# A change to a kernel

A Trainium2 kernel in raw Bass. Each change is traced through the code before it is run; then its result is given, and at the end why.

## The inputs

From the reference program:

~~~python
D_MODEL = 1024
BATCH = 1
SEQ = 512
DEPTH = 1
RWKV_WIDTH = 512
HEAD_DIM = 64
N_HEADS = RWKV_WIDTH // HEAD_DIM
CONV_WIDTH = D_MODEL - RWKV_WIDTH
CONV_KERNEL = 31
CONV_PAD = CONV_KERNEL // 2
DECAY_LORA = 64
ICLR_LORA = 64
GATE_LORA = 160
N_DIR = 2
D_FF = 2816
LN_EPS = 1e-5
GN_EPS = 64e-5
NORM_EPS = 1e-12
DEEPNORM_ALPHA = (2.0 * DEPTH) ** 0.25
DEEPNORM_BETA = (8.0 * DEPTH) ** -0.25
SHIFT_COLS = 3 * RWKV_WIDTH + N_DIR * DECAY_LORA + N_DIR * ICLR_LORA + GATE_LORA
IN_COLS = SHIFT_COLS + 2 * CONV_WIDTH
RWKV_SPLITS = (RWKV_WIDTH, 2 * RWKV_WIDTH, 3 * RWKV_WIDTH,
               3 * RWKV_WIDTH + N_DIR * DECAY_LORA,
               3 * RWKV_WIDTH + N_DIR * DECAY_LORA + N_DIR * ICLR_LORA)
kernel_name = "hybrid_rwkv7_conformer_conv_deepnorm_encoder"
~~~

The reference program's inputs, by name, type and shape:

~~~text
x: float32 [1, 512, 1024]
ffn1_w_in: float32 [1, 1024, 5632]
ffn1_w_out: float32 [1, 2816, 1024]
w_in: float32 [1, 1024, 2976]
mu_prev: float32 [1, 1952]
mu_next: float32 [1, 1952]
w0: float32 [1, 2, 512]
w2: float32 [1, 2, 64, 512]
a0: float32 [1, 2, 512]
a2: float32 [1, 2, 64, 512]
g2: float32 [1, 160, 512]
k_k: float32 [1, 512]
k_a: float32 [1, 512]
r_k: float32 [1, 8, 64]
lnx_g: float32 [1, 512]
lnx_b: float32 [1, 512]
conv_dw: float32 [1, 31, 512]
conv_b: float32 [1, 512]
conv_ln_g: float32 [1, 512]
conv_ln_b: float32 [1, 512]
w_out: float32 [1, 1024, 1024]
ffn2_w_in: float32 [1, 1024, 5632]
ffn2_w_out: float32 [1, 2816, 1024]
ln1_g: float32 [1, 1024]
ln1_b: float32 [1, 1024]
ln2_g: float32 [1, 1024]
ln2_b: float32 [1, 1024]
ln3_g: float32 [1, 1024]
ln3_b: float32 [1, 1024]
~~~

## The kernel

This version passes the check below. Parts that the changes do not touch are left out, as marked.

~~~python
from contextlib import ExitStack
import math
import concourse.bass as bass
from concourse import mybir
F32 = mybir.dt.float32
F32R = mybir.dt.float32r
F16 = mybir.dt.float16
U8 = mybir.dt.uint8
ALU = mybir.AluOpType
ACT = mybir.ActivationFunctionType
P = 128
SEQ = 512
# ... lines 13 to 16 left out
TAPS = 31
PAD = TAPS // 2
KT = D_MODEL // P
FT = D_FF // P
JT = WIDTH // P
# ... lines 22 to 44 left out
def param_columns():
    at, col = {}, 0
    for name, n in (("ln1_g", KT), ("ln1_b", KT), ("ln2_g", KT), ("ln2_b", KT), ("ln3_g", KT), ("ln3_b", KT),
                    ("mu_prev", 16), ("mu_next", 16), ("w0", 2 * JT), ("a0", 2 * JT), ("k_k", JT), ("k_a", JT),
                    ("r_k", JT), ("lnx_g", JT), ("lnx_b", JT), ("conv_dw", TAPS * JT), ("conv_b", JT),
                    ("conv_ln_g", JT), ("conv_ln_b", JT)):
        at[name] = col
        col += n
    return at, col
PAR, N_PAR = param_columns()
MU = {("r", j): j for j in range(4)} | {("k", j): 4 + j for j in range(4)} | {("v", j): 8 + j for j in range(4)}
MU |= {("wd", 0): 12, ("ad", 0): 13, ("gd", 0): 14, ("gd", 1): 15}
def encoder_block(nc, x_t, weights, params, lora, gate_tail, ident_c, head_ones_c, tri_c, level_c, out_t):
    spill = nc.dram_tensor("x1_spill", (P, KT * SEQ), F32, kind="Internal").ap()
    with ExitStack() as ctx:
        def sb(name, cols, dt=F32):
            return ctx.enter_context(nc.sbuf_tensor(name, [P, cols], dt))
        def sem(name):
            return ctx.enter_context(nc.semaphore(name))
        par = sb("par", N_PAR)
# ... lines 65 to 75 left out
        def at(name, offset, cols, dt=F32):
            return nc.alloc_sbuf_tensor_at(name, [P, cols], dt, offset=base + offset)
        raw = [at(f"w_raw{s}", 4096 * s, 1024) for s in range(2)]
        w_hi = [at(f"w_hi{s}", 8192 + 4096 * s, 1024, F32R) for s in range(2)]
        w_lo = [at(f"w_lo{s}", 16384 + 4096 * s, 1024, F32R) for s in range(2)]
        x_hi = at("x_hi", 24576, KT * SEQ, F32R)
        x_lo = at("x_lo", 40960, KT * SEQ, F32R)
        x32 = at("x32", 57344, KT * SEQ)
        h_hi = at("h_hi", 73728, FT * SEQ, F32R)
        h_lo = at("h_lo", 118784, FT * SEQ, F32R)
        sig = at("sig", 163840, 2 * SEQ)
        h_raw = at("h_raw", 167936, 2 * SEQ)
        y_ln = at("y_ln", 73728, KT * SEQ)
        sq_ln = at("sq_ln", 90112, KT * SEQ)
        x_back = at("x_back", 114688, KT * SEQ)
        std = at("std", 197120, SEQ)
        rstd = at("rstd", 199168, SEQ)
        level_f = at("level_f", 180736, 2 * LEVELS * P)
        ULEN = SEQ + 2 * PAD
        k_t = at("k_t", 57344, JT * SEQ)
        r_t = at("r_t", 65536, JT * SEQ)
        kk_t = at("kk_t", 73728, JT * SEQ)
        qr = at("qr", 81920, 2 * JT * 2 * SEQ)
        b_m = at("b_m", 114688, 2 * JT * SEQ)
        k_m = at("k_m", 131072, 2 * JT * SEQ)
        v_t = at("v_t", 147456, JT * SEQ)
        u_t = at("u_t", 155648, JT * ULEN)
        wag_t = at("wag_t", 164352, 4 * SEQ)
        lora_s = at("lora_s", 172544, 4 * 512)
        tmp = at("tmp", 180736, 10 * SEQ)
        fac = at("fac", 201216, 2 * JT * (NC - 1))
        tt_i = at("tt_i", 8192, 2 * 4 * P, F16)
        at_r = at("at_r", 10240, 2 * 4 * P, F16)
        x_i = at("x_i", 12288, 2 * 4 * P, F16)
        y_i = at("y_i", 14336, 2 * 4 * P, F16)
        r_i = at("r_i", 16384, 2 * 4 * P, F16)
        x_f = at("x_f", 20480, 2 * 4 * P)
        a_t = at("a_t", 24576, 2 * 2 * 4 * 512)
        inv = at("inv", 57344, 2 * 2 * 4 * P)
        y_t = at("y_t", 65536, JT * SEQ)
        b_tok = at("b_tok", 77824, 4 * P)
        k_tok = at("k_tok", 79872, 4 * P)
        state = at("state", 164352, 8 * P)
        s_new = at("s_new", 172544, 4 * P)
        v_tok = at("v_tok", 180736, NC * WIDTH)
        conv_t = at("conv_t", 188928, JT * SEQ)
        w_c = at("w_c", 197120, 8 * HEAD)
        u_c = at("u_c", 199168, 8 * HEAD)
        cn_std = at("cn_std_t", 131072, 2 * SEQ)
        cn_t = at("cn_t", 135168, JT * SEQ)
        conv_lo = at("conv_lo", 188928, JT * SEQ, F32R)
        gate_t = at("gate_t", 155648, JT * SEQ)
        gn_sq_t = at("gn_sq_t", 81920, JT * SEQ)
        gn_std_t = at("gn_std_t", 98304, JT * SEQ)
        assert base + 201312 <= nc.sbuf_usable_end, (base, nc.sbuf_usable_end)
        ps = [ctx.enter_context(nc.psum_tensor(f"bank{i}", [P, 512], F32)) for i in range(8)]
        def ch(t, j, n=1):
            return t[:, j * SEQ:(j + n) * SEQ]
        def col(name, j=0):
            return par[:, PAR[name] + j:PAR[name] + j + 1]
        consts_loaded = sem("consts_loaded")
        x_loaded = [sem(f"x_loaded{k}") for k in range(KT // 2)]
        lora_loaded = sem("lora_loaded")
        raw_landed = [sem(f"raw_landed{s}") for s in range(2)]
        hi_ready = sem("hi_ready")
        lo_ready = sem("lo_ready")
        weights_used = sem("weights_used")
        pairs_free = sem("pairs_free")
        sig_ready = sem("sig_ready")
        gated = sem("gated")
        h_high = sem("h_high")
        h_ready = sem("h_ready")
        x_high = sem("x_high")
        x_low = sem("x_low")
        ln_in = sem("ln_in")
        ln_sum = sem("ln_sum")
        ln_centered = sem("ln_centered")
        ln_squared = sem("ln_squared")
        ln_var = sem("ln_var")
        ln_std = sem("ln_std")
        ln_rstd = sem("ln_rstd")
        ln_norm = sem("ln_norm")
        ln_out = sem("ln_out")
        ones_set = sem("ones_set")
        eps_set = sem("eps_set")
        own_set = sem("own_set")
# ... lines 162 to 167 stand in the diff
        proj_part = sem("proj_part")
        vec = sem("vec")
        act_own = sem("act_own")
        tile_done = sem("tile_done")
        conv_done = sem("conv_done")
        cn_sum, cn_cent, cn_sq, cn_var, cn_root, cn_norm, cn_z, cn_sig, conv_out = (
            sem(n) for n in ("cn_sum", "cn_cent", "cn_sq", "cn_var", "cn_root", "cn_norm", "cn_z", "cn_sig", "conv_out"))
        kk_in, kk_sq, kk_ss, kk_norm, kk_ready = (sem(n) for n in ("kk_in", "kk_sq", "kk_ss", "kk_norm", "kk_ready"))
        act_in, lora_mm, lora_act, gate_mm, gate_out = (
            sem(n) for n in ("act_in", "lora_mm", "lora_act", "gate_mm", "gate_out"))
        cum_ready, exp_ready, mult_ready, prep_done, fac_in, fac_ready = (
            sem(n) for n in ("cum_ready", "exp_ready", "mult_ready", "prep_done", "fac_in", "fac_ready"))
        bonus_in, bonus_mm, bonus_out, vtok_mm, vtok_out = (
            sem(n) for n in ("bonus_in", "bonus_mm", "bonus_out", "vtok_mm", "vtok_out"))
        prod_mm, ring_free, prod_out = sem("prod_mm"), [sem("ring_free0"), sem("ring_free1")], sem("prod_out")
        at_ready, xf_ready, nw_mm, r_ready, z_mm, in_mm, inv_ready = (
            [sem(f"{n}{d}") for d in range(2)] for n in ("at_ready", "xf_ready", "nw_mm", "r_ready", "z_mm", "in_mm", "inv_ready"))
        lx_mm, t_ready, xn_mm, x_ready, yn_mm, y_ready = (
            [sem(f"{n}{d}") for d in range(2)] for n in ("lx_mm", "t_ready", "xn_mm", "x_ready", "yn_mm", "y_ready"))
        tok_mm, tok_out, w_mm, w_out_s, u_mm, u_out, y_mm, y_out, s_mm, s_sum, s_out = (
            sem(n) for n in ("tok_mm", "tok_out", "w_mm", "w_out_s", "u_mm", "u_out", "y_mm", "y_out", "s_mm",
                             "s_sum", "s_out"))
        gn_sum, gn_cent, gn_sq, gn_var, gn_std, gn_norm, gn_z, mix_high, mix_low, mix_in = (
            sem(n) for n in ("gn_sum", "gn_cent", "gn_sq", "gn_var", "gn_std", "gn_norm", "gn_z", "mix_high",
                             "mix_low", "mix_in"))
        stored = sem("stored")
        block = ctx.enter_context(nc.Block())
        turns = [(n, half) for n in range(NC) for half in range(2)]
        schedule = [("product", 0, p) for p in range(8)] + [("operand", 0, d) for d in range(2)]
        for i in range(len(turns) + 1):
            stages = [(what, i, m) for m in range(LEVELS) for what in ("ax", "xy")] + [("residual", i), ("second", i),
                                                                                      ("inverse", i)]
            fill = [("w", i - 1), ("u", i - 1), ("tokens", i - 1)] + [("y", i - 1, p) for p in range(4)] \
                if i else [("values", j) for j in range(JT)] + [("bonus", j) for j in range(JT - 1)]
            ahead = [("product", i + 1, p) for p in range(8)] if i + 1 < len(turns) else [("nothing",)] * 8
            fill += ahead[:2] + [("state", i - 1) if i else ("bonus", JT - 1)] + ahead[2:] + [("nothing",)]
            if i == len(turns) - 1:
                side = [[("conv_sum",)], [], [("conv_var",)], [], [("conv_root", 0), ("conv_root", 1)],
                        [("conv_root", 2), ("conv_root", 3)], []]
                side = [[f] + more for f, more in zip(fill, side)]
                side += [[("conv_norm", j), ("gate", j)] for j in range(JT)]
                side += [[("conv_swish",), ("head_sum", 0), ("head_sum", 1)], [("head_var", 0), ("conv_high", 0)],
                         [("head_var", 1), ("conv_high", 1)], [("head_root", 0), ("conv_high", 2)],
                         [("head_root", 1), ("conv_high", 3)], [("conv_low",)]]
                for before, stage in zip(side, stages):
                    schedule += before + [stage]
            elif i == len(turns):
                schedule += [("w", i - 1), ("head_gate", 0), ("u", i - 1), ("head_gate", 1), ("mix_weights", 0)]
                schedule += fill[3:7] + [("mix_weights", 1)]
                schedule += [(what, j) for what in ("head_sum", "head_var") for j in (2, 3)]
                schedule += [("head_split", 0), ("head_split", 1), ("head_root", 2), ("mix_weights", 2),
                             ("head_gate", 2), ("head_split", 2), ("head_root", 3), ("mix_weights", 3),
                             ("head_gate", 3), ("head_split", 3)]
                schedule += [("mix_weights", k) for k in range(4, KT + 2)]
            else:
                for before, stage in zip(fill, stages):
                    schedule += [before, stage]
                    if stage == ("ax", i, LEVELS - 1):
                        schedule += [("operand", i + 1, 0)]
                    if stage[0] == "inverse":
                        schedule += [("operand", i + 1, 1)]
        ring_use, uses = {}, 0
        for what, *which in schedule:
            count = {"product": 1, "conv_sum": 1, "conv_var": 1, "gate": 1, "head_sum": 1, "head_var": 1}.get(what, 0)
            if what == "tokens" and turns[which[0]][0] < NC - 1:
                count = 2
            for k in range(count):
                ring_use[(what, *which, k)] = (uses % 2, uses // 2)
# ... lines 236 to 241 stand in the diff
            return (half * 2 + d) * 4 + u
        def prod(half, d, u, what):
            c0 = unit(half, d, u) * 512 + {"qb": 0, "rb": 128, "qk": 256, "rk": 384}[what]
            return a_t[:, c0:c0 + 128]
        @block.sync
        def _(sp):
            for s in range(2):
                sp.dma_start(raw[s][:, :], weights[s]).then_inc(raw_landed[s], 16)
            for k in range(0, KT, 2):
                sp.dma_start(ch(x32, k, 2), x_t[:, k * SEQ:(k + 2) * SEQ]).then_inc(x_loaded[k // 2], 16)
            sp.dma_start(par[:, :], params).then_inc(consts_loaded, 16)
            sp.dma_start(ident[:, :], ident_c).then_inc(consts_loaded, 16)
            sp.dma_start(head_ones[:, :], head_ones_c).then_inc(consts_loaded, 16)
            sp.dma_start(tri[:, :], tri_c).then_inc(consts_loaded, 16)
            sp.dma_start(level_f[:, :], level_c).then_inc(consts_loaded, 16)
            with sp.Fori(1, N_ITEMS // 2) as t:
                for s in range(2):
                    g = t * 2
                    sp.wait_ge(hi_ready, g + (s - 1))
                    sp.wait_ge(lo_ready, g + (s - 1))
                    sp.dma_start(raw[s][:, :], weights[bass.ds(g + s, 1), :, :].rearrange("a p n -> (a p) n"))\
                        .then_inc(raw_landed[s], 16)
            for k in range(KT):
                sp.wait_ge(ln_out, 2 * KT + k + 1)
                sp.dma_start(out_t[:, k * SEQ:(k + 1) * SEQ], ch(x32, k)).then_inc(stored, 16)
            sp.wait_ge(stored, 16 * KT)
        @block.gpsimd
        def _(pool):
            pool.memset(ones[:, :], 1.0).then_inc(ones_set, 1)
            pool.wait_ge(ln_out, KT)
            pool.dma_start(spill, x32[:, :]).then_inc(spilled, 16)
            pool.wait_ge(weights_used, 2 + PROJ_IN)
            for j in range(JT):
                pool.memset(u_t[:, j * ULEN:j * ULEN + PAD], 0.0).then_inc(pads_set, 1)
# ... lines 276 to 281 stand in the diff
            pool.wait_ge(reloaded, 16)
        @block.tensor
        def _(pe):
            pe.sem_inc(weights_used, 2)
            pe.sem_inc(pairs_free, 2)
            for b in range(PROJ_BANKS):
                pe.sem_inc(proj_free[b], 1)
            def three(bank, s, k, high, low, start, stop):
                wh, wl = w_hi[s][:, k * P:(k + 1) * P], w_lo[s][:, k * P:(k + 1) * P]
                pe.matmul(bank[:, :], wh, high, start=start, stop=False)
                pe.matmul(bank[:, :], wh, low, start=False, stop=False)
                return pe.matmul(bank[:, :], wl, high, start=False, stop=stop)
            def up_pair(g, bank0, bank1, n_x):
                lag = 3
                pe.wait_ge(hi_ready, g + 2)
                pe.wait_ge(lo_ready, g + 2)
                for i in range(KT + lag):
                    for s, k, bank in ((0, i, bank0), (1, i - lag, bank1)):
                        if 0 <= k < KT:
                            if s == 0:
                                pe.wait_ge(x_low, KT * n_x + k + 1)
                            last = three(bank, s, k, ch(x_hi, k), ch(x_lo, k), k == 0, k == KT - 1)
                            if k == KT - 1:
                                last.then_inc(weights_used, 1)
            def up_tile(g, s, bank, n_x):
                pe.wait_ge(hi_ready, g + 1)
                pe.wait_ge(lo_ready, g + 1)
                for k in range(KT):
                    pe.wait_ge(x_low, KT * n_x + k + 1)
                    last = three(bank, s, k, ch(x_hi, k), ch(x_lo, k), k == 0, k == KT - 1)
                last.then_inc(weights_used, 1)
            def down_tile(g, s, f, high, low, first, last_one, order=range(KT), banks_read={}):
                pe.wait_ge(hi_ready, g + 1)
                pe.wait_ge(lo_ready, g + 1)
                for d in order:
                    if d in banks_read:
                        pe.wait_ge(*banks_read[d])
                    last = three(ps[d], s, d, high[:, bass.ds(f * SEQ, SEQ)], low[:, bass.ds(f * SEQ, SEQ)],
# ... lines 320 to 357 left out
            def lora(j):
                if j == 0:
                    pe.wait_ge(lora_loaded, 32)
                    pe.wait_ge(tile_done, 2)
# ... lines 362 to 386 left out
            def values(j):
                if j == 0:
                    pe.wait_ge(lora_act, 4 * 4)
                    pe.wait_ge(tile_done, 16)
# ... lines 391 to 407 left out
            def product(i, p):
                n, half = turns[i]
                if i < 2 and p == 0:
                    pe.wait_ge(prep_done, JT * (i + 1))
# ... lines 412 to 536 left out
                for d in range(2):
                    pe.wait_ge(inv_ready[d], i + 1)
                for d in range(2):
                    for u in range(4):
                        c0 = unit(half, d, u) * P
                        last = pe.matmul(ps[6][:, head_at(d, u)], inv[:, c0:c0 + P], w_c[:, head_at(d, u)],
                                         start=True, stop=True)
                last.then_inc(u_mm, 1)
            def run_y(i, p):
                n, half = turns[i]
                if p == 0:
                    pe.wait_ge(u_out, i + 1)
                    if i:
                        pe.wait_ge(s_sum, i) if turns[i - 1][0] < NC - 1 else pe.wait_ge(y_out, 2 * i)
                d, jj = pairs[p]
                if n:
                    pe.matmul(ps[7][:, pair_at(d, jj)], state_of(half, d, jj), qr_of(i, d, jj, 1),
                              start=True, stop=True)
                for u in (2 * jj, 2 * jj + 1):
                    o = ps[7][head_rows[u % 2], pair_at(d, jj)]
                    pe.matmul(o, u_c[:, head_at(d, u)], prod(half, d, u, "rb"), start=n == 0, stop=False,
                              skip_group_check=True)
                    last = pe.matmul(o, v_of(i, d, u), prod(half, d, u, "rk"), start=False, stop=True,
                                     skip_group_check=True)
                if p == len(pairs) - 1:
                    last.then_inc(y_mm, 1)
            def run_state(i):
                n, half = turns[i]
                if n == NC - 1:
                    return
                pe.wait_ge(tok_out, 2 * (i + 1))
                pe.wait_ge(y_out, 2 * (i + 1))
                for d, jj in pairs:
                    o, t = ps[7][:, pair_at(d, jj)], pair_at(d, jj)
                    pe.matmul(o, b_tok[:, t], u_c[:, t], start=True, stop=False)
                    last = pe.matmul(o, k_tok[:, t], v_of(i, d, 2 * jj, 2), start=False, stop=True)
                last.then_inc(s_mm, 1)
# ... lines 574 to 580 stand in the diff
                bank = ring("conv_var")
                for j in range(JT):
                    pe.wait_ge(cn_sq, j + 1)
                    last = pe.matmul(bank[:, :], ones[:, :], ch(cn_t, j), start=j == 0, stop=j == JT - 1)
                last.then_inc(cn_var, 1)
            def gate(j):
                bank = ring("gate", j)
                pe.matmul(bank[:, :], lora_s[:, 1024 + j * P:1024 + (j + 1) * P], ch(wag_t, 2), start=True, stop=False)
                pe.matmul(bank[:, :], lora_s[0:32, 1536 + j * P:1536 + (j + 1) * P], wag_t[0:32, 3 * SEQ:4 * SEQ],
                          start=False, stop=True).then_inc(gate_mm, 1)
            def head_sum(j):
                bank = ring("head_sum", j)
                pe.wait_ge(y_out, 2 * (len(turns) - 1 + j // 2))
                pe.matmul(bank[:, :], head_ones[:, :], ch(y_t, j), start=True, stop=True).then_inc(gn_sum, 1)
            def head_var(j):
                bank = ring("head_var", j)
                pe.wait_ge(gn_sq, j + 1)
                pe.matmul(bank[:, :], head_ones[:, :], ch(gn_sq_t, j), start=True, stop=True).then_inc(gn_var, 1)
            steps = {"values": values, "bonus": bonus, "product": product, "ax": ax_stage, "xy": xy_stage,
                     "residual": residual, "second": second, "inverse": inverse, "tokens": tokens, "w": run_w,
                     "u": run_u, "y": run_y, "state": run_state, "conv_sum": conv_sum, "conv_var": conv_var,
                     "gate": gate, "head_sum": head_sum, "head_var": head_var}
            for what, *which in schedule:
                if what in steps:
                    steps[what](*which)
            pe.wait_ge(inv_ready[0], len(turns))
            pe.wait_ge(inv_ready[1], len(turns))
            for i in range(KT):
                if i < JT:
                    pe.wait_ge(mix_low, i + 1)
                    down_tile(MIX_OUT + i, i % 2, i, x_hi[:, JT * SEQ:], conv_lo, i == 0, False,
                              order=(2, 3, 4, 5, 6, 7, 0, 1),
                              banks_read={b: (ring_free[b], (uses + 1 - b) // 2) for b in range(2)} if i == 0 else {})
                else:
                    pe.wait_ge(mix_low, i + 1)
                    down_tile(MIX_OUT + i, i % 2, i - JT, x_hi, x_lo, False, i == KT - 1)
            layer_sums(1)
# ... lines 618 to 620 left out
        def _(act):
# ... lines 622 to 639 left out
            def norm(n):
# ... lines 641 to 646 left out
                for k in range(KT):
                    act.wait_ge(ln_norm, KT * n + k + 1)
                    gain = dict(scale=col(f"ln{n + 1}_g", k), bias=col(f"ln{n + 1}_b", k))
# ... lines 650 to 661 left out
            def decay_tanh():
                act.wait_ge(tile_done, 1)
# ... lines 664 to 670 left out
            def rates(j):
                if j:
                    act.wait_ge(prep_done, 2 * j)
                else:
                    act.wait_ge(kk_ready, JT)
                    act.wait_ge(tile_done, 2 + JT + 2)
                    act.activation(ch(wag_t, 2, 2), ch(wag_t, 2, 2), ACT.Sigmoid).then_inc(act_in, 1)
                for d in range(2):
                    act.wait_ge(lora_mm, 4 * j + 2 * d + 1)
                    act.activation(ch(tmp, 5 * d), ps[4 + 2 * d][:, :], ACT.Sigmoid, bias=col("w0", d * JT + j))\
                        .then_inc(lora_act, 1)
                    act.wait_ge(lora_mm, 4 * j + 2 * d + 2)
                    act.activation(ch(tmp, 5 * d + 1), ps[5 + 2 * d][:, :], ACT.Sigmoid, bias=col("a0", d * JT + j))\
                        .then_inc(lora_act, 1)
                    act.wait_ge(lora_act, 4 * j + 2 * d + 2)
                    act.activation(ch(tmp, 5 * d + 2), ch(tmp, 5 * d + 1), ACT.Identity, scale=col("k_a", j),
# ... lines 687 to 699 left out
            for q, (what, j) in enumerate(PROJ):
# ... lines 701 to 704 left out
                if what == "conv_gate":
                    act.activation(u_t[:, j * ULEN + PAD:j * ULEN + PAD + SEQ], bank[:, :], ACT.Sigmoid)\
# ... lines 707 to 724 left out
            def values(j):
                if j == 0:
                    act.wait_ge(prep_done, 2 * JT)
# ... lines 728 to 773 left out
                    act.wait_ge(tok_out, 2 * i + t + 1)
                    act.sem_inc(ring_free[b], 1)
            def run_w(i):
                act.wait_ge(w_mm, i + 1)
                act.activation(w_c[:, :], ps[6][:, :], ACT.Copy).then_inc(w_out_s, 1)
            def run_u(i):
                act.wait_ge(u_mm, i + 1)
                act.activation(u_c[:, :], ps[6][:, :], ACT.Copy).then_inc(u_out, 1)
            def conv_sum():
                for j in range(JT):
                    act.wait_ge(cn_cent, j + 1)
                    act.activation(ch(cn_t, j), ch(conv_t, j), ACT.Square).then_inc(cn_sq, 1)
            def conv_var():
                b = ring_use[("conv_var", 0)][0]
                act.wait_ge(cn_var, 1)
                act.activation(ch(cn_std, 0), ps[b][:, :], ACT.Sqrt, scale=1.0 / WIDTH, bias=eps[1][:, :])\
                    .then_inc(cn_root, 1)
                act.wait_ge(cn_root, 1)
                act.sem_inc(ring_free[b], 1)
            def conv_norm(j):
                act.wait_ge(cn_norm, j + 1)
                act.activation(ch(conv_t, j), ch(conv_t, j), ACT.Identity, scale=col("conv_ln_g", j),
                               bias=col("conv_ln_b", j)).then_inc(cn_z, 1)
                act.wait_ge(cn_z, j + 1)
                act.activation(ch(cn_t, j), ch(conv_t, j), ACT.Sigmoid).then_inc(cn_sig, 1)
            def conv_high(j):
                act.wait_ge(conv_out, j + 1)
                act.activation(ch(x_hi, JT + j), ch(conv_t, j), ACT.Copy).then_inc(mix_high, 1)
            def mix_weights(k):
                high(MIX_OUT + k, k % 2, (MIX_OUT + k) // 2)
            def head_gate(j):
                act.wait_ge(gn_norm, j + 1)
                act.activation(ch(y_t, j), ch(y_t, j), ACT.Identity, scale=col("lnx_g", j), bias=col("lnx_b", j))\
                    .then_inc(gn_z, 1)
            def head_split(j):
                act.wait_ge(mix_in, j + 1)
                act.activation(ch(x_hi, j), ch(y_t, j), ACT.Copy).then_inc(mix_high, 1)
# ... lines 811 to 817 stand in the diff
                act.sem_inc(ring_free[b], 1)
            def head_sum(j):
                act.wait_ge(gn_cent, j + 1)
                act.activation(ch(gn_sq_t, j), ch(y_t, j), ACT.Square).then_inc(gn_sq, 1)
            def head_var(j):
                b = ring_use[("head_var", j, 0)][0]
                act.wait_ge(gn_var, j + 1)
                act.activation(ch(gn_std_t, j), ps[b][:, :], ACT.Sqrt, scale=1.0 / HEAD, bias=eps[3][:, :])\
                    .then_inc(gn_std, 1)
                act.wait_ge(gn_std, j + 1)
                act.sem_inc(ring_free[b], 1)
            steps = {"values": values, "xy": xy_stage, "residual": residual, "second": second, "inverse": inverse,
                     "tokens": tokens, "w": run_w, "u": run_u, "conv_sum": conv_sum, "conv_var": conv_var,
                     "conv_norm": conv_norm, "conv_high": conv_high, "gate": gate, "head_sum": head_sum,
                     "head_var": head_var, "head_gate": head_gate, "head_split": head_split,
                     "mix_weights": mix_weights}
            for what, *which in schedule:
                if what in steps:
                    steps[what](*which)
            norm(1)
            swiglu(FFN2_IN, FFN2_OUT, 1, 1)
            norm(2)
        @block.vector
        def _(dve):
            own_steps = [0]
            def step(ins):
                own_steps[0] += 1
                ins.then_inc(vec, 1)
                dve.wait_ge(vec, own_steps[0])
            def low(g, s):
                dve.wait_ge(hi_ready, g + 1)
                dve.tensor_tensor(w_lo[s][:, :], raw[s][:, :], w_hi[s][:, :].bitcast(F32), ALU.subtract)\
                    .then_inc(lo_ready, 1)
            def swiglu(in0, out0, e, last):
                with dve.Fori(0, FT // 2) as i:
                    for s in range(2):
                        g = i * 4 + (in0 + 2 * s)
# ... lines 855 to 857 left out
                        dve.tensor_tensor(ch(h_raw, s), ps[2 * s][:, :], ch(sig, s), ALU.mult).then_inc(gated, 1)
# ... lines 859 to 861 left out
                        dve.tensor_tensor(ch(h_raw, s), ps[2 * s + 1][:, :], ch(h_raw, s), ALU.mult)\
# ... lines 863 to 874 left out
            def norm(n, items_done, x, residual):
                for k in range(KT):
                    dve.wait_ge(sums_done, (KT - 1) * n + k + 1) if k < KT - 1 else \
                        dve.wait_ge(weights_used, 2 + items_done)
                    dve.scalar_tensor_tensor(ch(y_ln, k), ch(x, k), residual, ps[k][:, :], ALU.mult, ALU.add)\
                        .then_inc(ln_in, 1)
                if n < 2:
                    low(items_done + 1, 1)
                dve.wait_ge(ln_sum, n + 1)
                for k in range(KT):
                    dve.scalar_tensor_tensor(ch(y_ln, k), ps[0][:, :], -1.0 / D_MODEL, ch(y_ln, k), ALU.mult, ALU.add)\
                        .then_inc(ln_centered, 1)
                dve.wait_ge(ln_std, n + 1)
                dve.reciprocal(rstd[:, :], std[:, :]).then_inc(ln_rstd, 1)
                dve.wait_ge(ln_rstd, n + 1)
                for k in range(KT + 2):
                    if k < KT:
                        dve.tensor_tensor(ch(y_ln, k), ch(y_ln, k), rstd[:, :], ALU.mult).then_inc(ln_norm, 1)
                    if n < 2 and k >= 2:
                        dve.wait_ge(x_high, KT * (n + 1) + k - 1)
                        dve.tensor_tensor(ch(x_lo, k - 2), ch(x32, k - 2), ch(x_hi, k - 2).bitcast(F32), ALU.subtract)\
                            .then_inc(x_low, 1)
            for n, value in enumerate((4 * LN_EPS, LN_EPS, 4 * LN_EPS, GN_EPS)):
                dve.memset(eps[n][:, :], value).then_inc(eps_set, 1)
            step(dve.memset(h_reset[:, :], 1.0))
            step(dve.memset(h_reset[:, :].rearrange("p (c t) -> p c t", c=NC)[:, :, 0:1], 0.0))
            low(0, 0)
            low(1, 1)
            for k in range(KT):
                dve.wait_ge(x_high, k + 1)
                dve.tensor_tensor(ch(x_lo, k), ch(x32, k), ch(x_hi, k).bitcast(F32), ALU.subtract).then_inc(x_low, 1)
            dve.wait_ge(consts_loaded, 80)
            step(dve.tensor_copy(level[:, :], level_f[:, :]))
            dve.tensor_copy(ident_h[:, :], ident[:, :]).then_inc(diag_set, 1)
            dve.tensor_scalar(minus_h[:, :], ident[:, :], -1.0, None, ALU.mult).then_inc(diag_set, 1)
            p0, n0 = PAR["mu_prev"], PAR["mu_next"]
            step(dve.tensor_tensor(own[:, 0:16], par[:, p0:p0 + 16], par[:, n0:n0 + 16], ALU.add))
            dve.tensor_scalar(own[:, 0:16], own[:, 0:16], -1.0, 1.0, ALU.mult, ALU.add).then_inc(own_set, 1)
            dve.tensor_scalar(own[:, 16:16 + JT], par[:, PAR["k_a"]:PAR["k_a"] + JT], -1.0, 1.0, ALU.mult, ALU.add)\
# ... lines 914 to 923 stand in the diff
                    step(dve.scalar_tensor_tensor(ch(conv_t, j), window, weight, ch(conv_t, j), ALU.mult, ALU.add))
                else:
                    dve.scalar_tensor_tensor(ch(conv_t, j), window, weight, ch(conv_t, j), ALU.mult, ALU.add)\
                        .then_inc(conv_done, 1)
            def kk_normalized(j):
                dve.wait_ge(kk_norm, j + 1)
                step(dve.tensor_scalar(ch(tmp, j), ch(tmp, j), NORM_EPS, None, ALU.max))
                step(dve.reciprocal(ch(tmp, j), ch(tmp, j)))
                dve.tensor_tensor(ch(kk_t, j), ch(kk_t, j), ch(tmp, j), ALU.mult).then_inc(kk_ready, 1)
            def sums(j, directions):
                for d in directions:
                    if j == 0 and d == 0:
                        dve.wait_ge(kk_ready, JT)
                    rate, a, kd, cum, past = (ch(tmp, 5 * d + i) for i in range(5))
                    c_view = cum.rearrange("p (c t) -> p c t", c=NC)
                    p_view = past.rearrange("p (c t) -> p c t", c=NC)
                    dve.wait_ge(mult_ready, 2 * j + d + 1)
                    step(dve.tensor_tensor_scan(cum, h_reset[:, :], rate, 0.0, ALU.mult, ALU.add))
                    step(dve.tensor_tensor(p_view, c_view, c_view[:, :, MID:MID + 1].to_broadcast([P, NC, CHUNK]),
                                           ALU.subtract))
                    f0 = (d * JT + j) * (NC - 1)
                    dve.tensor_tensor(fac[:, f0:f0 + NC - 1].rearrange("p (c a) -> p c a", a=1),
                                      p_view[:, 0:NC - 1, CHUNK - 1:CHUNK], c_view[:, 1:NC, MID:MID + 1],
                                      ALU.add).then_inc(fac_in, 1)
                    dve.tensor_tensor(rate, past, rate, ALU.subtract).then_inc(cum_ready, 1)
                    step(dve.tensor_tensor(kd, kd, ch(k_t, j), ALU.mult))
                    step(dve.tensor_tensor(a, a, ch(kk_t, j), ALU.mult))
            def operands(j, directions):
                for d in directions:
                    a, kd = ch(tmp, 5 * d + 1), ch(tmp, 5 * d + 2)
                    slot = (d * JT + j) * SEQ
                    q_view = qr[:, 2 * slot:2 * slot + 2 * SEQ].rearrange("p (c w t) -> p c w t", c=NC, w=2)
                    i, w = 6 * j + 3 * d, 3 * d
                    dve.wait_ge(exp_ready, i + 1)
                    dve.tensor_tensor(b_m[:, slot:slot + SEQ], a, power(w), ALU.mult)
                    dve.tensor_tensor(k_m[:, slot:slot + SEQ], kd, power(w), ALU.mult)
                    dve.wait_ge(exp_ready, i + 2)
                    dve.scalar_tensor_tensor(q_view[:, :, 0, :], ch(kk_t, j).rearrange("p (c t) -> p c t", c=NC), -1.0,
                                             power(w + 1).rearrange("p (c t) -> p c t", c=NC), ALU.mult, ALU.mult)
                    dve.wait_ge(exp_ready, i + 3)
                    step(dve.tensor_tensor(q_view[:, :, 1, :], ch(r_t, j).rearrange("p (c t) -> p c t", c=NC),
                                           power(w + 2).rearrange("p (c t) -> p c t", c=NC), ALU.mult))
                    if d:
                        step(dve.tensor_tensor(ch(k_t, j), ch(tmp, 2), kd, ALU.add))
                        dve.scalar_tensor_tensor(ch(k_t, j), ch(k_t, j), col("r_k", j), ch(r_t, j),
                                                 ALU.mult, ALU.mult).then_inc(bonus_in, 1)
                        dve.wait_ge(bonus_in, j + 1)
                    dve.sem_inc(prep_done, 1)
# ... lines 972 to 978 left out
            for q, (what, j) in enumerate(PROJ):
# ... lines 980 to 982 left out
                if what == "conv_value":
                    dve.wait_ge(weights_used, g + 3)
                    dve.wait_ge(proj_free[(q - 1) % PROJ_BANKS], 2 + q // PROJ_BANKS)
                    u = u_t[:, j * ULEN + PAD:j * ULEN + PAD + SEQ]
                    step(dve.tensor_tensor(u, bank[:, :], u, ALU.mult))
                    dve.sem_inc(free, 1)
                    dve.sem_inc(tile_done, 1)
                elif what != "conv_gate":
# ... lines 991 to 996 left out
                    step(dve.scalar_tensor_tensor(later, bank[:, 0:SEQ - 1], col("mu_prev", m), later,
                                                  ALU.mult, ALU.add))
                    step(dve.scalar_tensor_tensor(earlier, bank[:, 1:SEQ], col("mu_next", m), earlier,
                                                  ALU.mult, ALU.add))
                    dve.sem_inc(free, 1)
                    dve.sem_inc(tile_done, 1)
                    if what == "k":
                        dve.tensor_scalar(ch(kk_t, j), ch(k_t, j), col("k_k", j), None, ALU.mult).then_inc(kk_in, 1)
                for part, *which in between.get(q, []):
                    part(*which)
            def bonus(j):
                dve.wait_ge(bonus_mm, j + 1)
                dve.tensor_tensor(ch(v_t, j), ps[6 + j % 2][:, :], ch(v_t, j), ALU.mult).then_inc(bonus_out, 1)
            def product(i, p):
                n, half = turns[i]
                d, u = divmod(p, 4)
                b = ring_use[("product", i, p, 0)][0]
                dve.wait_ge(prod_mm, 8 * i + p + 1)
                if i >= 2 and p == 0:
                    dve.wait_ge(y_mm, i - 1)
                c0 = unit(half, d, u) * 512
                dve.tensor_tensor(a_t[:, c0:c0 + 512], ps[b][:, :], tri[:, d * 512:(d + 1) * 512], ALU.mult)\
                    .then_inc(prod_out, 1)
                dve.wait_ge(prod_out, 8 * i + p + 1)
                dve.sem_inc(ring_free[b], 1)
            def operand(i, d):
                half = turns[i][1]
                c0 = unit(half, d, 0) * 512
                dve.tensor_tensor(at_r[:, d * 512:(d + 1) * 512].rearrange("p (u s) -> p u s", u=4),
                                  a_t[:, c0:c0 + 4 * 512].rearrange("p (u w) -> p u w", u=4)[:, :, 0:P],
                                  ident[:, :].rearrange("p (a s) -> p a s", a=1).to_broadcast([P, 4, P]),
                                  ALU.add).then_inc(at_ready[d], 1)
            def some_taps(count):
                for _ in range(count):
                    if taps:
                        tap(*taps.pop(0))
            def ax_stage(i, m):
                for d in range(2):
                    dve.wait_ge(lx_mm[d], i * LEVELS + m + 1)
                    l0 = (d * LEVELS + m) * P
                    dve.tensor_tensor(tt_i[:, d * 512:(d + 1) * 512].rearrange("p (u s) -> p u s", u=4),
                                      ps[2 + d][:, :].rearrange("p (u s) -> p u s", u=4),
# ... lines 1039 to 1045 stand in the diff
                some_taps(2)
            def inverse(i):
                some_taps(2)
            def run_y(i, p):
                n, half = turns[i]
                if p < 3:
                    return
                dve.wait_ge(y_mm, i + 1)
                for d in range(2):
                    dst = y_t[:, 2 * half * SEQ:(2 * half + 2) * SEQ].rearrange("p (j c t) -> p j c t", j=2, c=NC)[
                        :, :, chunk(n, d), :]
                    src = ps[7][:, 2 * d * CHUNK:(2 * d + 2) * CHUNK].rearrange("p (j t) -> p j t", j=2)
                    if n < NC // 2:
                        dve.tensor_copy(dst, src).then_inc(y_out, 1)
                    else:
                        dve.tensor_tensor(dst, src, dst, ALU.add).then_inc(y_out, 1)
            def run_state(i):
                n, half = turns[i]
                if n == NC - 1:
                    return
                dve.wait_ge(s_mm, i + 1)
                now = state[:, half * 4 * P:(half + 1) * 4 * P]
                if n:
                    dve.tensor_tensor(s_new[:, :], ps[7][:, :], now, ALU.add).then_inc(s_sum, 1)
                else:
                    dve.tensor_copy(s_new[:, :], ps[7][:, :]).then_inc(s_sum, 1)
                dve.wait_ge(s_sum, i + 1)
                for d in range(2):
                    for jj in range(2):
                        f = (d * JT + 2 * half + jj) * (NC - 1) + (n if d == 0 else NC - 2 - n)
                        c0 = (2 * d + jj) * P
                        dve.scalar_tensor_tensor(now[:, c0:c0 + P], s_new[:, c0:c0 + P], fac[:, f:f + 1],
                                                 head_ones[:, :], ALU.mult, ALU.mult).then_inc(s_out, 1)
            def conv_sum():
                b = ring_use[("conv_sum", 0)][0]
                dve.wait_ge(cn_sum, 1)
                for j in range(JT):
                    dve.scalar_tensor_tensor(ch(conv_t, j), ps[b][:, :], -1.0 / WIDTH, ch(conv_t, j),
                                             ALU.mult, ALU.add).then_inc(cn_cent, 1)
                dve.wait_ge(cn_cent, JT)
                dve.sem_inc(ring_free[b], 1)
            def conv_root(p):
                if p == 0:
                    dve.wait_ge(cn_root, 1)
                part = slice(p * P, (p + 1) * P)
                step(dve.reciprocal(ch(cn_std, 1)[:, part], ch(cn_std, 0)[:, part]))
            def conv_norm(j):
                dve.tensor_tensor(ch(conv_t, j), ch(conv_t, j), ch(cn_std, 1), ALU.mult).then_inc(cn_norm, 1)
            def conv_swish():
                for j in range(JT):
                    dve.wait_ge(cn_sig, j + 1)
                    dve.tensor_tensor(ch(conv_t, j), ch(conv_t, j), ch(cn_t, j), ALU.mult).then_inc(conv_out, 1)
            def conv_low():
                for j in range(JT):
                    dve.wait_ge(mix_high, j + 1)
                    dve.tensor_tensor(ch(conv_lo, j), ch(conv_t, j), ch(x_hi, JT + j).bitcast(F32), ALU.subtract)\
# ... lines 1102 to 1105 left out
            def head_sum(j):
                b = ring_use[("head_sum", j, 0)][0]
                dve.wait_ge(gn_sum, j + 1)
                dve.scalar_tensor_tensor(ch(y_t, j), ps[b][:, :], -1.0 / HEAD, ch(y_t, j), ALU.mult, ALU.add)\
# ... lines 1110 to 1112 left out
            def head_root(j):
                dve.wait_ge(gn_std, j + 1)
                step(dve.reciprocal(ch(gn_std_t, j), ch(gn_std_t, j)))
                dve.tensor_tensor(ch(y_t, j), ch(y_t, j), ch(gn_std_t, j), ALU.mult).then_inc(gn_norm, 1)
            def head_gate(j):
                dve.wait_ge(gn_z, j + 1)
                step(dve.tensor_tensor(ch(y_t, j), ch(y_t, j), ch(v_t, j), ALU.add))
                dve.tensor_tensor(ch(y_t, j), ch(y_t, j), ch(gate_t, j), ALU.mult).then_inc(mix_in, 1)
# ... lines 1121 to 1136 left out
def kernel(**inputs):
# ... lines 1138 to 1173 left out
    order = sorted(PAR, key=PAR.get)
# ... lines 1175 to 1203 left out
~~~

## The check

Each version is built for the chip and then run in the instruction-level simulator with its race detector on. The run must end, and the outputs must be finite and agree with the reference within bounds. A version can fail by a data race, a semaphore race, a deadlock, NaN or inf, wrong values, a read of memory that it has not written, or a refusal by the build. The simulator fills memory that was never written with NaN and refuses most reads of bytes that still belong to an earlier tile.

## Change 1, to the kernel above

~~~diff
--- before.py
+++ after.py
@@ -162,6 +162,7 @@
         diag_set = sem("diag_set")
         sums_done = sem("sums_done")
         pads_set = sem("pads_set")
+        pool_taps = sem("pool_taps")
         spilled = sem("spilled")
         reloaded = sem("reloaded")
         proj_free = [sem(f"proj_free{b}") for b in range(PROJ_BANKS)]
@@ -236,6 +237,8 @@
                 uses += 1
         def power(w):
             return ch(tmp, (3, 0, 4, 8, 9, 5)[w])
+        def tap_weight(j, k):
+            return par[:, PAR["conv_dw"] + k * JT + j:PAR["conv_dw"] + k * JT + j + 1]
         def chunk(n, d):
             return n if d == 0 else NC - 1 - n
         def unit(half, d, u):
@@ -276,6 +279,17 @@
                 pool.memset(u_t[:, (j + 1) * ULEN - PAD:(j + 1) * ULEN], 0.0).then_inc(pads_set, 1)
             pool.dma_start(lora_s[:, 0:1536], lora).then_inc(lora_loaded, 16)
             pool.dma_start(lora_s[0:32, 1536:2048], gate_tail).then_inc(lora_loaded, 16)
+            pool.wait_ge(prep_done, 2 * JT)
+            pool.wait_ge(tile_done, 16 + JT)
+            j = JT - 1
+            for k in range(TAPS):
+                window, weight = u_t[:, j * ULEN + k:j * ULEN + k + SEQ], tap_weight(j, k)
+                if k == 0:
+                    last = pool.tensor_scalar(ch(conv_t, j), window, weight, col("conv_b", j), ALU.mult, ALU.add)
+                else:
+                    pool.wait_ge(pool_taps, k)
+                    last = pool.scalar_tensor_tensor(ch(conv_t, j), window, weight, ch(conv_t, j), ALU.mult, ALU.add)
+                last.then_inc(pool_taps, 1)
             pool.wait_ge(y_mm, len(turns))
             pool.wait_ge(spilled, 16)
             pool.dma_start(x_back[:, :], spill).then_inc(reloaded, 16)
@@ -574,7 +588,7 @@
             def conv_sum():
                 bank = ring("conv_sum")
                 for j in range(JT):
-                    pe.wait_ge(conv_done, j + 1)
+                    pe.wait_ge(conv_done, j + 1) if j < JT - 1 else pe.wait_ge(pool_taps, TAPS)
                     last = pe.matmul(bank[:, :], ones[:, :], ch(conv_t, j), start=j == 0, stop=j == JT - 1)
                 last.then_inc(cn_sum, 1)
             def conv_var():
@@ -811,7 +825,7 @@
             def gate(j):
                 b = ring_use[("gate", j, 0)][0]
                 if j == 0:
-                    act.wait_ge(conv_done, JT)
+                    act.wait_ge(cn_sum, 1)
                 act.wait_ge(gate_mm, j + 1)
                 act.activation(ch(gate_t, j), ps[b][:, :], ACT.Copy).then_inc(gate_out, 1)
                 act.wait_ge(gate_out, j + 1)
@@ -914,10 +928,10 @@
                 .then_inc(own_set, 1)
             swiglu(FFN1_IN, FFN1_OUT, 0, 0)
             norm(0, PROJ_IN, x32, 2 * ALPHA)
-            taps = [(j, k) for j in range(JT) for k in range(TAPS)]
+            taps = [(j, k) for j in range(JT - 1) for k in range(TAPS)]
             def tap(j, k):
                 window = u_t[:, j * ULEN + k:j * ULEN + k + SEQ]
-                weight = par[:, PAR["conv_dw"] + k * JT + j:PAR["conv_dw"] + k * JT + j + 1]
+                weight = tap_weight(j, k)
                 if k == 0:
                     step(dve.tensor_scalar(ch(conv_t, j), window, weight, col("conv_b", j), ALU.mult, ALU.add))
                 elif k < TAPS - 1:
@@ -1039,13 +1053,13 @@
                                       level[:, l0:l0 + P].rearrange("p (a s) -> p a s", a=1).to_broadcast([P, 4, P]),
                                       ALU.mult).then_inc(t_ready[d], 1)
             def xy_stage(i, m):
-                some_taps((3, 3, 3, 2, 0, 0, 1)[m])
+                some_taps((2, 2, 2, 2, 1, 1, 1)[m])
             def residual(i):
-                some_taps(2)
+                some_taps(1)
             def second(i):
-                some_taps(2)
+                some_taps(1)
             def inverse(i):
-                some_taps(2)
+                some_taps(1)
             def run_y(i, p):
                 n, half = turns[i]
                 if p < 3:
~~~

### Trace

1. The diff, hunk by hunk.
- Hunk 1 adds the semaphore `pool_taps`.
- Hunk 2 adds `tap_weight(j, k)`, a one-column slice of `par`.
- Hunk 3 gives Pool 31 taps for j = 3: it reads `u_t` and `par`, writes `conv_t`, waits on `prep_done`, `tile_done` and `pool_taps`, and increments `pool_taps`.
- Hunk 4 makes PE's fourth wait in `conv_sum` `pool_taps >= 31`.
- Hunk 5 makes ACT's first `gate` wait `cn_sum >= 1`.
- Hunk 6 cuts the DVE tap list to j = 0..2 and uses the helper.
- Hunk 7 changes how many taps DVE takes per stage.

2. Constants. `v_tok` begins at 180736 and takes `NC * WIDTH` floats, with `conv_t` at 188928 behind it: 8192 bytes, which fits NC = 4 at WIDTH 512. So `turns` has 8 entries. The xy tuple has seven entries, so LEVELS = 7.

3. Weights. `PAR["conv_dw"] + k * JT + j` is the same expression as before. For j = 3, k = 0 it is offset 3; for k = 30 it is 123, the last of 124 columns. `par` comes from a DMA counted on `consts_loaded`. Pool does not wait on that, but DVE passes `dve.wait_ge(consts_loaded, 80)` before any `prep_done`, so Pool's wait inherits it.

4. Is every byte of the window final? The window for j = 3 is columns 3*542 + k onward, 512 wide. For k = 30 it ends at 1626 + 542 = 2168, exactly 4 * ULEN. The middle is written by ACT's sigmoid and then DVE's multiply, which `step` waits for before `dve.sem_inc(tile_done, 1)`. Sixteen tiles of r, k, v, wd, ad, gd plus four conv_value tiles make 20 increments, and Pool waits for `16 + JT` = 20. conv_gate does not increment this count. All four products are complete, whatever the tile order.

5. The pads. Pool itself wrote them by memset with `pads_set` increments, and Pool has no `pads_set` wait before its first tap. The Trainium skill says consecutive Pool instructions are no barrier between Q7 cores, but core k serves the same 16 partitions in each instruction, and memset and tap both cover all 128. Each core therefore reads only what it wrote. A detector may still want a semaphore path. DVE's `pads_set` wait must lie in omitted lines; none is printed between the projection loop and `head_gate`. If it comes before the last `tile_done`, the path exists. Besides that, the memsets are followed by Pool's lora DMAs, whose `lora_loaded` feeds PE, then ACT, DVE and `prep_done`. The location of DVE's wait cannot be settled from the printed text, and a small risk remains.

6. Is the destination free when Pool starts? `conv_t` chunk 3 is bytes 195072 to 197120. `tmp` slot 7 starts at 180736 + 14336 = 195072, so it is the same chunk: `kd` for d = 1. Its last readers are DVE's `k_m` product and `step(dve.tensor_tensor(ch(k_t, j), ch(tmp, 2), kd, ALU.add))`. That step and `dve.wait_ge(bonus_in, j + 1)` precede `prep_done`. Two increments for each of four j give 8, and Pool waits for `2 * JT` = 8. ACT's writes to this slot precede those readers. `v_tok` ends at 188928 and `w_c` starts at 197120, so neither neighbour touches the chunk. The destination is free.

7. Pool's chain. Tap 0 writes with bias and raises `pool_taps` to 1. Tap 1 waits for 1, tap 15 for 15, tap 30 for 30, and the last raises it to 31. Each read-modify-write waits for its predecessor, and only Pool increments this semaphore. The operands are fp32 SBUF tensors and [P,1] SBUF scalars, with no PSUM. The skill does not list `scalar_tensor_tensor` for GpSimd either way. Its bar on PSUM operands is not met, and the general elementwise path exists there. A builder refusal is possible but has no support in the code.

8. PE. For j = 0, 1, 2 it waits on `conv_done` 1, 2, 3, which DVE raises at k = 30 of each j. For j = 3 it waits for `pool_taps >= 31`. No wait for `conv_done` 4 remains in the printed code: the only other one was ACT's, and it is replaced. `cn_sum` goes up on the last matmul.

9. Does `gate_t` overwrite live `u_t`? `gate_t` takes 155648 to 163840, inside `u_t` (to 164320). ACT's first gate write now needs `cn_sum >= 1`. That increment follows PE's waits on `conv_done` 3 and `pool_taps` 31, so every DVE and Pool tap has read its window. The new wait covers more than the old one would with three DVE groups.

10. Does that wait close a cycle? `conv_sum` stands before the first stage of turn 7, the gates later. ACT's own `conv_sum` already needs `cn_cent`, hence `cn_sum`, so the added wait is already met when reached.

11. Do DVE's taps finish before its own `conv_sum`? The list has 3 * 31 = 93 taps. Per turn, xy gives 2+2+2+2+1+1+1 = 11, and residual, second and inverse give 3, so 14. Turns 0 to 6 run all 17 stages, since each `fill` has 17 entries (for i = 0: 4 + 3 + 2 + 1 + 6 + 1). That is 98 slots for 93 taps. After turn 5 there are 84, and turn 6 reaches 93 at its tenth slot. The old numbers were 126 for 124. Margin is five slots, so PE's wait for `conv_done` 3 is met by work placed before DVE blocks on `cn_sum`.

12. Pool's queue. The lora DMAs are issued before the new waits, so `lora_loaded` does not depend on them. The spill is issued earlier too. Neither `prep_done` 8 nor `tile_done` 20 needs a later Pool action. PE's `y_mm` 8 comes after `conv_sum`, and Pool waits for it only after all taps. The reload into `x_back` is delayed at most, and still precedes `wait_ge(reloaded, 16)`. No cycle.

13. Later users of `conv_t`: DVE centers it after `cn_sum`, which orders Pool's last write. ACT squares after `cn_cent`. Values use the same tap order and bias, so the sum is unchanged.

14. Weighing. The riskiest new access is Pool's write of `conv_t` chunk 3 over `tmp` slot 7, closed by `pool.wait_ge(prep_done, 2 * JT)`. The remaining doubts are the pads' semaphore path and the builder's acceptance of the Pool operation. The forecast is a pass.

Verdict before the run: it passes the check (chance of passing: 80 in 100).

### Result

The version was refused by the build.

~~~text
ValueError: I-181: Engine Pool is invalid for TensorScalarPtr instruction. Must be DVE. A scalar_tensor_tensor runs only on the Vector engine (DVE), and the compiler refuses the program. Use nc.vector.scalar_tensor_tensor
  line 1214, in kernel: encoder_block(nc, out_t=out_t, **aps)
  line 271, in encoder_block: @block.gpsimd
  line 291, in _: last = pool.scalar_tensor_tensor(ch(conv_t, j), window, weight, ch(conv_t, j), ALU.mult, ALU.add)
~~~

## Trying a fix

The message says that a `scalar_tensor_tensor` runs only on DVE. Change 1 added the call `pool.scalar_tensor_tensor(ch(conv_t, j), window, weight, ...)`, first reached at k = 1. The `pool.tensor_scalar` of k = 0 was built before it without a complaint. Step 7 left this refusal open. The repair must keep the taps on Pool, so each becomes a `tensor_scalar` multiply and a `tensor_tensor` add, with a 512-column scratch. Chunk 0 of `kk_t`, bytes 73728 to 75776, serves: its last printed read precedes `prep_done` 8, and `y_t` ends at 73728 while `b_tok` starts at 77824. Two increments for each of 30 taps after the first give 61, or `2 * TAPS - 1`, which PE must await. No other printed Pool line makes the refused call.

~~~diff
--- before.py
+++ after.py
@@ -288,6 +288,8 @@
                     last = pool.tensor_scalar(ch(conv_t, j), window, weight, col("conv_b", j), ALU.mult, ALU.add)
                 else:
-                    pool.wait_ge(pool_taps, k)
-                    last = pool.scalar_tensor_tensor(ch(conv_t, j), window, weight, ch(conv_t, j), ALU.mult, ALU.add)
+                    pool.wait_ge(pool_taps, 2 * k - 1)
+                    pool.tensor_scalar(ch(kk_t, 0), window, weight, None, ALU.mult).then_inc(pool_taps, 1)
+                    pool.wait_ge(pool_taps, 2 * k)
+                    last = pool.tensor_tensor(ch(conv_t, j), ch(kk_t, 0), ch(conv_t, j), ALU.add)
                 last.then_inc(pool_taps, 1)
             pool.wait_ge(y_mm, len(turns))
@@ -589,5 +591,5 @@
                 bank = ring("conv_sum")
                 for j in range(JT):
-                    pe.wait_ge(conv_done, j + 1) if j < JT - 1 else pe.wait_ge(pool_taps, TAPS)
+                    pe.wait_ge(conv_done, j + 1) if j < JT - 1 else pe.wait_ge(pool_taps, 2 * TAPS - 1)
                     last = pe.matmul(bank[:, :], ones[:, :], ch(conv_t, j), start=j == 0, stop=j == JT - 1)
                 last.then_inc(cn_sum, 1)
~~~

Both replacement operations are ordinary elementwise ones on fp32 SBUF operands. The multiply waits for 2k - 1, so the previous add has read the scratch; the add waits for 2k; the last add gives 61. Later writers of these bytes, such as `y_ln`, follow `cn_sum`. Risks are a left-out reader of `kk_t` chunk 0 and the pads' semaphore path, which the refusal may have hidden. Both look small, so a pass is expected. Chance of passing: 84 in 100.

The patched version passed the check.

The run confirms that the build accepts the multiply and add on Pool and that the check finds no fault in the scratch or the pads; it was not run on a chip. The patch cures the fault for the check. It costs 30 more Pool instructions and the fused form. `kk_t` chunk 1 would likely also serve. The 30 later taps add 60 increments; tap 0 supplies the 61st.

## Why change 1 failed

The rule is the builder's, known from the message alone: `scalar_tensor_tensor` belongs to the Vector engine, whatever memories and dtypes its operands have. Before the change every tap was issued from `dve`, so the fused form was legal there.

On a chip. The build refuses this version, so no program exists and nothing reaches a chip.

The trace in hindsight. Step 7 reached the deciding line and passed over it. It relied on "the general elementwise path exists there" and held that a refusal "has no support in the code". That was an assumption: a fused operation with a tensor and a pointer scalar was taken as legal because simpler elementwise ones are. The printed lines gave a hint, though no proof: every `scalar_tensor_tensor` printed in the kernel before the change is issued from `dve`, and the only compute that Pool is seen to do there is `memset`.

Step 14 kept the doubt but did not call it the riskiest point; it gave that place to the `conv_t` overlay. The recount agrees on 14 taps per turn, 98 slots for 93 taps, 20 increments of `tile_done`, and the byte ranges of `conv_t` and `gate_t`. One number in step 11 is off: after 84 slots the 93rd tap falls in turn 6's ninth slot, not its tenth, which leaves the margin of five as stated. The pad doubt of step 5 concerns lines that also stand in the patched version, which passed the check. The second route of that step, through `lora_loaded`, is not shown by the printed lines: no wait there makes the lora DMAs follow the completion of the memsets.

To carry over. When a change moves a vector instruction to Pool, check that the very operation, and not just its memories and dtypes, is allowed on that engine. `scalar_tensor_tensor` is Vector only, while the patched version builds with `tensor_scalar` followed by `tensor_tensor` on Pool.
